# A change to a kernel

A Trainium2 kernel in raw Bass. Each change is traced through the code before it is run; then its result is given, and at the end why.

## The inputs

From the reference program:

~~~python
D_MODEL = 2048
BATCH = 1
SEQ = 256
DEPTH = 1
N_MIXERS = 2
EPS = 1e-6
ML_HEADS = 8
ML_DQK = 128
ML_DV = 256
ML_CHUNK = 64
GATE_CAP = 15.0
SW_HEADS = 32
SW_KV_HEADS = 4
SW_HEAD_DIM = 64
SW_WINDOW = 128
SW_BLOCK = 128
D_FF = 5632
CONV_WIDTH = 3
kernel_name = "hybrid_mlstm_swa_convffn_adaln"
_drawn_inputs = setup_inputs
def setup_inputs(seed: int = 0) -> dict:
    key = jax.random.key(seed)
    ks = jax.random.split(key, 24)
    D, F = D_MODEL, D_FF
    H = ML_HEADS
    ml_in = 2 * H * ML_DQK + 2 * H * ML_DV + 2 * H
    sw_in = (SW_HEADS + 2 * SW_KV_HEADS) * SW_HEAD_DIM
    def nrm(k, shape, scale):
        return jax.random.normal(k, shape, jnp.float32) * scale
    f_bias = jnp.linspace(3.0, 6.0, H, dtype=jnp.float32)
    gate_bias = jnp.concatenate([nrm(ks[4], (H,), 0.1), f_bias + nrm(ks[5], (H,), 0.1)])
    return {
        "x": nrm(ks[0], (BATCH, SEQ, D), 1.0),
        "c": nrm(ks[1], (BATCH, D), 1.0),
        "l0_w_mod": nrm(ks[2], (D, 6 * D), 0.5 * D ** -0.5),
        "l0_b_mod": nrm(ks[3], (6 * D,), 0.01),
        "l0_w_in": nrm(ks[6], (D, ml_in), D ** -0.5),
        "l0_gate_bias": gate_bias,
        "l0_h_norm": 1.0 + nrm(ks[7], (H * ML_DV,), 0.02),
        "l0_w_out": nrm(ks[8], (H * ML_DV, D), (H * ML_DV) ** -0.5),
        "l0_w_up": nrm(ks[9], (D, 2 * F), D ** -0.5),
        "l0_conv_w": nrm(ks[10], (CONV_WIDTH, 2 * F), CONV_WIDTH ** -0.5),
        "l0_conv_b": nrm(ks[11], (2 * F,), 0.01),
        "l0_w_down": nrm(ks[12], (F, D), F ** -0.5),
        "l1_w_mod": nrm(ks[13], (D, 6 * D), 0.5 * D ** -0.5),
        "l1_b_mod": nrm(ks[14], (6 * D,), 0.01),
        "l1_w_qkv": nrm(ks[15], (D, sw_in), D ** -0.5),
        "l1_q_norm": 1.0 + nrm(ks[16], (SW_HEAD_DIM,), 0.02),
        "l1_k_norm": 1.0 + nrm(ks[17], (SW_HEAD_DIM,), 0.02),
        "l1_sinks": nrm(ks[18], (SW_HEADS,), 1.0),
        "l1_w_out": nrm(ks[19], (SW_HEADS * SW_HEAD_DIM, D), (SW_HEADS * SW_HEAD_DIM) ** -0.5),
        "l1_w_up": nrm(ks[20], (D, 2 * F), D ** -0.5),
        "l1_conv_w": nrm(ks[21], (CONV_WIDTH, 2 * F), CONV_WIDTH ** -0.5),
        "l1_conv_b": nrm(ks[22], (2 * F,), 0.01),
        "l1_w_down": nrm(ks[23], (F, D), F ** -0.5),
    }
def setup_inputs(seed=0):
    import zlib
    import numpy as np
    out = dict(_drawn_inputs(seed))
    spreads = {}
    factors = {'l0_b_mod': 4.938, 'l0_h_norm': 78.974, 'l0_conv_b': 87.613}
    for name, (base, spread) in spreads.items():
        noise = np.random.default_rng([zlib.crc32(name.encode()), seed]).standard_normal(out[name].shape)
        drawn = base * np.exp(spread * noise) if base else spread * noise
        out[name] = __import__('jax').numpy.asarray(drawn.astype(out[name].dtype))
    for name, factor in factors.items():
        out[name] = (out[name] * factor).astype(out[name].dtype)
    return out
~~~

## The kernel

This version passes the check below. Parts that the changes do not touch are left out, as marked.

~~~python
import concourse.bass as bass
from concourse import mybir
from contextlib import ExitStack
def hybrid_mlstm_convffn_adaln_kernel(nc, x_d, c_d, w_mod, b_mod, w_in, gate_bias, h_norm, w_out,
                                      w_up, conv_w, conv_b, w_down, out_d):
    f32 = mybir.dt.float32
    f32r = mybir.dt.float32r
    ALU = mybir.AluOpType
    ACT = mybir.ActivationFunctionType
    ds = bass.ds
    P = 128
    SEQ, D = x_d.shape[1], x_d.shape[2]
    TB = SEQ // P
    KT = D // P
    H = gate_bias.shape[0] // 2
    DV = h_norm.shape[0] // H
    DK = (w_in.shape[1] - 2 * H * DV - 2 * H) // (2 * H)
    F = w_down.shape[0]
    FT = F // P
    COL_K, COL_V, COL_O, COL_G = H * DK, 2 * H * DK, 2 * H * DK + H * DV, 2 * H * DK + 2 * H * DV
    EPS, GATE_CAP = 1e-6, 15.0
    QUARTER = 512
    UNIT = D
    HALF = UNIT // 2
    MASKED = 1e4
    assert (TB, KT, DK, DV, H) == (2, 16, 128, 256, 8) and FT == 44
    K_FIRST = 6
    PAIRS = (K_FIRST // 2, (KT - K_FIRST) // 2)
    PASS = ([("V", j) for j in range(4)] + [("O", j) for j in range(4)]
            + [("K", 0), ("K", 1), ("Q", 0), ("Q", 1)],
            [("K", 0), ("K", 1), ("Q", 0), ("Q", 1)]
            + [(kind, j) for j in range(4) for kind in "VO"])
    STRIPS = len(PASS[0])
    V_PASS1 = STRIPS * PAIRS[0]
    V_VO = V_PASS1 + 4 * PAIRS[1]
    V_OUT = V_PASS1 + STRIPS * PAIRS[1]
    STRIP_COL = {"K": COL_K, "Q": 0, "V": COL_V, "O": COL_O}
    U_OUT = V_OUT // 2
    CHUNKS = [16, 16, 12]
    U_UP, U_DOWN, u = [], [], U_OUT + 16
    for n in CHUNKS:
        U_UP.append(u)
        U_DOWN.append(u + 2 * n)
        u += 3 * n
    N_UNITS = u
    F_TILE = [0, 16, 32]
    OUT_ORDER = [(0, 0), (0, 1), (0, 2), (1, 0), (1, 1), (1, 2), (0, 3), (1, 3)] \
        + [(q, g) for q in (2, 3) for g in range(4)]
    PAIR0 = F_TILE
    C_SH1, C_SC1, C_G1, C_SH2, C_SC2, C_G2 = (D * n for n in range(6))
    MOD_ORDER = [C_SC1, C_SH1, C_G1, C_SC2, C_SH2, C_G2]
    M0_COLS, M1_COLS = K_FIRST * P, (KT - K_FIRST) * P
    MODS_ALONE = 2 * KT
    MOD_SLOT = [V_PASS1 + p for p in (5, 7, 8, 10, 12, 13, 15, 17, 18)] \
        + [V_VO + e for e in (0, 1, 3, 4, 6, 8, 9, 11, 13, 14, 16, 18, 19, 21, 23, 24, 26, 28, 29, 31, 33, 34,
                              36, 38)] \
        + [V_OUT + f for f in (2, 4, 5, 7, 9, 10, 12, 13, 15, 17, 19, 21, 23, 26, 28)]
    assert len(MOD_SLOT) == 3 * KT
    MOD_WIDE = 2 * KT
    WIDE_LOADS = KT // 4
    MOD_LOAD = [V_PASS1 + 5, V_PASS1 + 6] + [max(V_PASS1 + 6, p + 11) for p in MOD_SLOT[:MOD_WIDE]] \
        + [V_OUT + 11, V_OUT + 11] + [max(V_OUT + 11, p + 11) for p in MOD_SLOT[MOD_WIDE:-4]]
    E_SCORES, E_PV, E_HT, E_HEAD = 6, 10, 14, 5
    E_GATE = 19
    ROW_KB = (96, 97, 98, 99, 100, 102, 111, 112)
    KQ_TURN = [PAIRS[1] * (s + 1) + 1 for s in range(4)]
    KQ_COPY = [r + 2 for r in KQ_TURN]
    with ExitStack() as ctx:
        def sem(name):
            return ctx.enter_context(nc.semaphore(name))
        KB = 1024
        BASE = (nc.sbuf_base + 63) // 64 * 64
        def place(name, shape, offset, dt=f32):
            return nc.alloc_sbuf_tensor_at(name, shape, dt, offset=BASE + offset)
# ... lines 75 to 82 left out
        m_bc = [place(f"m_bc{h}", [P, SEQ], ROW_KB[h] * KB) for h in range(H)]
# ... lines 84 to 86 left out
        hm_full = place("hm_full", [P, KT, 2, SEQ], 120 * KB)
        xnT = hm_full[:, :, 1, :]
        mod_wide = place("mod_wide", [P, 2, D], 136 * KB)
        o_acc = place("o_acc", [P, H, TB, DV], 152 * KB)
        o_hi = place("o_hi", [P, KT * SEQ], 152 * KB, f32r)
        act_hi = place("act_hi", [P, 16 * SEQ], 152 * KB, f32r)
        xn0 = place("xn0", [P, TB, D], 152 * KB)
        v = place("v", [P, H, TB, DV + 1], 168 * KB)
        o_lo = place("o_lo", [P, KT * SEQ], 168 * KB, f32r)
        act_lo = place("act_lo", [P, 16 * SEQ], 168 * KB, f32r)
        V_END = 168 * KB + 4 * H * TB * (DV + 1)
        kq = place("kq", [P, 2 * H, SEQ], V_END)
        sq_junk = place("sq_junk", [P, TB * QUARTER], 185 * KB)
        kq_rows = kq[:].rearrange("p f (t d) -> p f t d", t=TB)
        ss_quarter = place("ss_quarter", [P, TB, 5], 192 * KB)
        rstd_diag = place("rstd_diag", [P, TB, P], 193 * KB)
        tail = V_END + 16 * KB
        c_rows = place("c_rows", [KT, P], 96 * KB)
        hn_rows = place("hn_rows", [KT, P], 96 * KB + 512)
        cv_rows = place("cv_rows", [2 * FT, 4, P], 97 * KB)
        weights = place("weights", [P, 384], 104 * KB)
        probs = place("probs", [P, 384], 104 * KB + 1536)
        gated = place("gated", [P, TB, DV], 107 * KB)
        o_sig = place("o_sig", [P, TB, DV], 109 * KB)
        h_junk = place("h_junk", [P, TB, DV], 113 * KB)
        a_em = place("a_em", [P, 4, H], 115 * KB)
        f_row = place("f_row", [H, SEQ], 113 * KB)
        th_i = place("th_i", [H, SEQ], 114 * KB)
        neg_lf = place("neg_lf", [H, SEQ], 115 * KB)
        neg_b = place("neg_b", [H, SEQ], 116 * KB)
        a_row = place("a_row", [H, SEQ], 117 * KB)
        neg_m = place("neg_m", [H, SEQ], 118 * KB)
        em_row = place("em_row", [H, SEQ], 119 * KB)
        y_acc = place("y_acc", [P, TB, D], 184 * KB)
        conv_gate = place("conv_gate", [P, 2, SEQ], 80 * KB)
        conv_val = place("conv_val", [P, 2, SEQ], 82 * KB)
        act_full = place("act_full", [P, 2, SEQ], 84 * KB)
        up_sum = place("up_sum", [P, 2, SEQ], 86 * KB)
        ident = place("ident", [P, P], tail)
        ones = place("ones", [P, P], tail + 512)
        mask = place("mask", [P, SEQ], tail + KB)
        wg_hi = place("wg_hi", [P, 2 * H * KT], tail + 2 * KB, f32r)
        wg_lo = place("wg_lo", [P, 2 * H * KT], tail + 3 * KB, f32r)
        wg_raw = place("wg_raw", [P, KT, 2 * H], tail + 5 * KB)
        F_ROW0 = 8 * H
        m_row = place("m_row", [H, SEQ], tail + 5 * KB)
        ones_row = place("ones_row", [H, SEQ], tail + 4 * KB)
        y_tmp = place("y_tmp", [P, TB, QUARTER], tail + 2 * KB)
        cT = place("cT", [P, KT], tail + 6144)
        hnT = place("hnT", [P, KT], tail + 6208)
        cvT = place("cvT", [P, 4 * 2 * FT], tail + 6272)
        scale_p = place("scale_p", [P, KT], tail + 7680)
        shift_p = place("shift_p", [P, KT], tail + 7744)
        small = place("small", [P, 14, TB], tail + 7808)
        (ss, ms, rstd, den_sq, h_ss, h_ms, minus_half) = (small[:, n, :] for n in range(7))
        gate_b, gate_b15 = small[0:H, 11, :], small[0:H, 12, :]
        h_scale = small[:, 13, :]
        ps = ctx.enter_context(nc.psum_tensor("ps", [P, 8, 512], f32))
        m_rows_d = nc.dram_tensor("m_rows", [H, SEQ], f32, kind="Internal").ap()
        c_in, hn_in, cv_in, gb_in = sem("c_in"), sem("hn_in"), sem("cv_in"), sem("gb_in")
        sp_began = sem("sp_began")
        x_in = [sem(f"x_in{t}") for t in range(TB)]
        wg_in = sem("wg_in")
        consts_made = sem("consts_made")
        pool_step = sem("pool_step")
        m0_in = [sem(f"m0_in{s}") for s in range(8)]
        m0_used, m0_summed = sem("m0_used"), sem("m0_summed")
        m1_in = [sem(f"m1_in{s}") for s in range(3)]
        m1_used = sem("m1_used")
        half_in = [sem(f"half_in{s}") for s in range(8)]
        raw_in = [sem(f"raw_in{s}") for s in range(4)]
        raw_done = sem("raw_done")
        w_hi_made = sem("w_hi_made")
        half_done = sem("half_done")
        evac0, seeded, evac1 = sem("evac0"), sem("seeded"), sem("evac1")
        mod_in = [sem(f"mod_in{s}") for s in range(2)]
        wide_in = [sem(f"wide_in{s}") for s in range(2)]
        mod_done = sem("mod_done")
        acc_cleared = sem("acc_cleared")
        acc_first = [sem(f"acc_first{s}") for s in range(2)]
        acc_ready = [sem(f"acc_ready{s}") for s in range(2)]
        colsum_done = sem("colsum_done")
        silu_c = sem("silu_c")
        params_T = sem("params_T")
        params_made = sem("params_made")
        sc_made = sem("sc_made")
        sq_made = sem("sq_made")
        ms_made = sem("ms_made")
        rstd_made = sem("rstd_made")
        xn_made = sem("xn_made")
        xT_ready = sem("xT_ready")
        xT_copied = sem("xT_copied")
        ss_summed, eps_set = sem("ss_summed"), sem("eps_set")
        y_last, z_made, diag_made, rstd_row, t_made = (sem("y_last"), sem("z_made"), sem("diag_made"),
                                                       sem("rstd_row"), sem("t_made"))
        hm_hi_made, hm_scaled, hm_made = sem("hm_hi_made"), sem("hm_scaled"), sem("hm_made")
        wg_hi_made, wg_made = sem("wg_hi_made"), sem("wg_made")
        kqT_ready, kqT_copied = sem("kqT_ready"), sem("kqT_copied")
        g_ready, f_copied = sem("g_ready"), sem("f_copied")
        gb_scaled = sem("gb_scaled")
        th_made, ef_made, lf_made = sem("th_made"), sem("ef_made"), sem("lf_made")
        b_made, a_made, m_made, nm_made, em_made = (sem("b_made"), sem("a_made"), sem("m_made"),
                                                    sem("nm_made"), sem("em_made"))
        aem_ready, aem_made = sem("aem_ready"), sem("aem_made")
        g_summed = sem("g_summed")
        g_copied = sem("g_copied")
        low_taken, up_made, conv_done = sem("low_taken"), sem("up_made"), sem("conv_done")
        y_taken, y_seeded = sem("y_taken"), sem("y_seeded")
# ... lines 195 to 201 stand in the diff
        hT_ready, tanh_made, sig_made = sem("hT_ready"), sem("tanh_made"), sem("sig_made")
        gated_made, o_hi_made, o_made = sem("gated_made"), sem("o_hi_made"), sem("o_made")
        y_scaled = sem("y_scaled")
        x_added = sem("x_added")
        conv_base, tap1_made = sem("conv_base"), sem("tap1_made")
        silu_made, act_hi_made, prod_made = sem("silu_made"), sem("act_hi_made"), sem("prod_made")
        pair_done = sem("pair_done")
        out_stored = sem("out_stored")
        RAW0 = 8
        SUM_BANK = (3, 0)
        def m0_adds(i):
            return (1,) if i % 2 == 0 else (0, 1)
        def m0_added(i):
            return sum(len(m0_adds(j)) for j in range(i + 1)), sum(2 - len(m0_adds(j)) for j in range(i + 1))
        def mod_place(k):
            if MOD_WIDE <= k < 3 * KT:
                j = k - MOD_WIDE
                if j % 4 >= 2:
                    return mod_wide[:, j % 2, :], wide_in[j % 2], j // 4 + 1
                return mod_raw[:, j % 2, :], mod_in[j % 2], MOD_WIDE // 2 + j // 4 + 1
            return mod_raw[:, k % 2, :], mod_in[k % 2], k // 2 + 1 - (WIDE_LOADS if k >= 3 * KT else 0)
        def strip_of(vh):
            n = int(vh >= V_PASS1)
            m, kp = divmod(vh - n * V_PASS1, PAIRS[n])
            return n, n * STRIPS + m, n * PAIRS[0] + kp
        def strip_banks(m):
            return 4 + 2 * (m % 2)
        def strip_sums(n, m):
            kind, j = PASS[n][m - n * STRIPS]
            if kind in "VO":
                buf = v if kind == "V" else o_acc
                return [buf[:, 2 * j:2 * j + 2, t, 0:DV] for t in range(TB)]
            f = (H if kind == "Q" else 0) + 4 * j
            return [kq_rows[:, f:f + 4, t, :] for t in range(TB)]
        def bank_heads(n, m, b):
            heads = 2 if PASS[n][m - n * STRIPS][0] in "VO" else 4
            return ps[:, strip_banks(m) + b, :].rearrange("p (h d) -> p h d", h=heads)
        def head_at(e, offset):
            h, rest = divmod(e - offset, E_HEAD)
            return h if rest == 0 and 0 <= h < H else None
        def wait_from_1(engine, semaphore, count):
            if count > 0:
                engine.wait_ge(semaphore, count)
# ... lines 245 to 340 left out
                  .then_inc(mod_in[0], 16)
            def load_down_chunk(n, first):
                for q in range(first, 4):
                    for r in range(CHUNKS[n] // 4):
                        load(U_DOWN[n] + q * (CHUNKS[n] // 4) + r,
                             b_src(w_down, P * F_TILE[n] + 4 * P * r, QUARTER * q), 4)
            with sp.Fori(0, KT // 2 - 1) as i:
                for r in range(4):
                    if r == 0:
                        load_g2(0, i)
                    load(U_UP[0] + 4 + r,
                         a_src(w_up, 2 * P * (i + 1) + P * (r // 2) + (F if r % 2 else 0)), KT,
                         plus=4 * i)
            load_g2(KT // 2 - 1)
            load_down_chunk(0, 0)
            with sp.Fori(0, CHUNKS[1] // 2) as i:
                for r in range(4):
                    if r == 3:
                        load_g2(KT // 2, i)
                    load_up(1, i, r, 4 * i)
            load_down_chunk(1, 0)
            with sp.Fori(0, CHUNKS[2] // 2) as i:
                for r in range(4):
                    load_up(2, i, r, 4 * i)
            load_down_chunk(2, 0)
            for q in range(4):
                for t in range(TB):
                    sp.wait_ge(x_added, 2 + 2 * (4 + q) + t + 1)
                    sp.dma_start(out_d[0, t * P:(t + 1) * P, q * QUARTER:(q + 1) * QUARTER],
                                 x[:, t, q * QUARTER:(q + 1) * QUARTER]).then_inc(out_stored, 16)
            sp.wait_ge(out_stored, 16 * 4 * TB)
        @block.gpsimd
        def _(pool):
            pool.sem_inc(raw_done, RAW0)
            pool.sem_inc(mod_done, 2)
            pool.sem_inc(y_scaled, 4)
            pool.sem_inc(x_added, 2)
            pool.sem_inc(pair_done, 2)
            nc.gpsimd.memset(ident[:], 0.0).then_inc(pool_step, 1)
            nc.gpsimd.memset(mask[:], 0.0).then_inc(pool_step, 1)
            pool.wait_ge(pool_step, 2)
            nc.gpsimd.affine_select(out=ident[:], in_=ident[:], compare_op=ALU.not_equal, fill=1.0,
                                    base=0, pattern=[[-1, P]], channel_multiplier=1)\
                     .then_inc(consts_made, 1)
            nc.gpsimd.affine_select(out=mask[:, 0:P], in_=mask[:, 0:P], compare_op=ALU.is_ge,
                                    fill=MASKED, base=0, pattern=[[1, P]], channel_multiplier=-1)\
                     .then_inc(consts_made, 1)
            nc.gpsimd.memset(ones[:], 1.0).then_inc(consts_made, 1)
            nc.gpsimd.memset(minus_half, -0.5).then_inc(consts_made, 1)
            def clear_acc(n):
                nc.gpsimd.memset(acc[:, n % 2, :], 0.0).then_inc(acc_cleared, 1)
                pool.wait_ge(acc_cleared, n + 1)
                col = MOD_ORDER[n]
                pool.dma_start(acc[0:1, n % 2, :], b_mod[col:col + D].rearrange("(a n) -> a n", a=1))\
                    .then_inc(acc_ready[n % 2], 16)
            pool.wait_ge(sq_made, TB)
            nc.gpsimd.tensor_scalar(ms, ss, 1.0 / D, EPS, ALU.mult, ALU.add).then_inc(ms_made, 1)
            pool.wait_ge(ms_made, 1)
            nc.gpsimd.tensor_tensor(rstd, ms, minus_half, ALU.pow).then_inc(rstd_made, 1)
            pool.wait_ge(colsum_done, 4)
            clear_acc(2)
            pool.wait_ge(colsum_done, 6)
            clear_acc(3)
            pool.dma_start(wg_raw[:], w_in[:, COL_G:COL_G + 2 * H].rearrange("(k p) n -> p k n", p=P))\
                .then_inc(wg_in, 16)
            pool.wait_ge(wg_in, 16)
            for j in range(4):
                src = wg_raw[:, j // 2 * 8:j // 2 * 8 + 8, j % 2 * H:(j % 2 + 1) * H]
                hi = wg_hi[:, j * 8 * H:(j + 1) * 8 * H].rearrange("p (k h) -> p k h", h=H)
                lo = wg_lo[:, j * 8 * H:(j + 1) * 8 * H].rearrange("p (k h) -> p k h", h=H)
# ... lines 411 to 417 stand in the diff
                pool.wait_ge(tanh_made, h + 1)
                nc.gpsimd.tensor_scalar(o_sig[:], o_sig[:], 0.5, 0.5, ALU.mult, ALU.add)\
                         .then_inc(sig_made, 1)
            nc.gpsimd.memset(v[:, :, :, DV], 1.0).then_inc(v_ones, 1)
            pool.wait_ge(g_ready, 1)
            nc.gpsimd.memset(ones_row[:], 1.0).then_inc(consts_made, 1)
            pool.wait_ge(m_made, 1)
            pool.dma_start(m_rows_d[:, :], m_row[:]).then_inc(m_out, 16)
# ... lines 426 to 431 stand in the diff
            clear_acc(4)
            for h in range(5, H):
                head(h)
            def add_y(i):
                for t in range(TB):
                    pool.wait_ge(y_scaled, 4 + 2 * i + t + 1)
                    part = x[:, t, ds(i * QUARTER, QUARTER)]
                    nc.gpsimd.tensor_tensor(part, part, y_tmp[:, t, :], ALU.add).then_inc(x_added, 1)
            for t in range(TB):
                pool.wait_ge(x_in[t], 32)
            nc.gpsimd.memset(ss_quarter[:, :, 4], EPS).then_inc(eps_set, 1)
            with pool.Fori(0, 3) as i:
                add_y(i)
            pool.wait_ge(colsum_done, 10)
            clear_acc(5)
            pool.wait_ge(ss_summed, 1)
            nc.gpsimd.tensor_tensor(rstd, ms, minus_half, ALU.pow).then_inc(rstd_made, 1)
            for n, tiles in enumerate(CHUNKS):
                with pool.Fori(0, tiles // 2) as i:
                    for k in range(2):
                        pair = F_TILE[n] + k
                        part = ds((2 * i + k) * SEQ, SEQ)
                        pool.wait_ge(silu_made, 2 * i + pair + 1)
                        pool.wait_ge(conv_done, 4 * i + 2 * pair + 2)
                        nc.gpsimd.tensor_tensor(act_full[:, k, :], conv_gate[:, k, :],
                                                conv_val[:, k, :], ALU.mult).then_inc(prod_made, 1)
                        pool.wait_ge(prod_made, 2 * i + pair + 1)
                        pool.wait_ge(act_hi_made, 2 * i + pair + 1)
                        nc.gpsimd.tensor_tensor(act_lo[:, part], act_full[:, k, :],
                                                act_hi[:, part].bitcast(f32), ALU.subtract)\
                                 .then_inc(pair_done, 1)
        @block.scalar
        def _(act):
            def split_hi(v, plus=0):
                if v >= 2 * N_UNITS:
                    return
# ... lines 468 to 486 left out
            def normalise(n):
                act.wait_ge(rstd_made, n + 1)
                for t in range(TB):
                    nc.scalar.activation(xn0[:, t, :], x[:, t, :], ACT.Copy,
                                         scale=rstd[:, t:t + 1]).then_inc(xn_made, 1)
# ... lines 492 to 497 left out
            def modulate_hi(n, first, last):
                for k in range(first, last):
                    nc.scalar.activation(hm_hi[:, k, :], xnT[:, k, :], ACT.Identity,
                                         bias=shift_p[:, k:k + 1], scale=scale_p[:, k:k + 1])\
# ... lines 502 to 528 left out
            def scale_shift(n, count, src, out, plus_one):
                act.wait_ge(colsum_done, count)
                if plus_one:
                    nc.scalar.activation(out, src, ACT.Copy, bias=1.0).then_inc(sc_made, 1)
# ... lines 533 to 579 left out
                if p == V_PASS1 - 2:
                    scale_shift(0, 4, ps[:, SUM_BANK[0], K_FIRST:KT], scale_p[:, K_FIRST:KT], True)
                    scale_shift(1, 6, ps[:, SUM_BANK[1], K_FIRST:KT], shift_p[:, K_FIRST:KT], False)
                    act.wait_ge(sc_made, 4)
                if p >= V_PASS1 - 2:
                    k = K_FIRST + 2 * (p - (V_PASS1 - 2))
                    modulate_hi(0, k, k + 2)
            for p in range(V_PASS1, V_VO):
                slot_hi(p)
                if p == V_PASS1:
                    store_strip(STRIPS - 1)
                    seed_strip(STRIPS + 1)
                elif (p - V_PASS1) % PAIRS[1] == 0:
                    take_strip(STRIPS + (p - V_PASS1) // PAIRS[1] - 1)
                if p - V_PASS1 in KQ_COPY:
                    copy_kqT(KQ_COPY.index(p - V_PASS1))
                k = K_FIRST + 4 + 2 * (p - V_PASS1)
                if k < KT:
                    modulate_hi(0, k, k + 2)
            def copy_g_bc(b, count, bank):
                act.wait_ge(g_summed, count)
                nc.scalar.activation(g_bc[:, b * QUARTER:(b + 1) * QUARTER], ps[:, bank, :],
                                     ACT.Copy).then_inc(g_copied, 1)
            def attend(e):
                if e == 0:
                    act.wait_ge(g_ready, 1)
                    nc.scalar.activation(f_row[:], ps[F_ROW0:F_ROW0 + H, 2, 0:SEQ], ACT.Copy)\
                             .then_inc(f_copied, 1)
                    act.wait_ge(gb_scaled, 1)
                    nc.scalar.activation(th_i[:], ps[0:H, 2, 0:SEQ], ACT.Tanh, bias=gate_b15[:, 0:1],
                                         scale=1.0 / GATE_CAP).then_inc(th_made, 1)
                    act.wait_ge(f_copied, 1)
                    nc.scalar.activation(f_row[:], f_row[:], ACT.Tanh, bias=gate_b15[:, 1:2],
                                         scale=1.0 / GATE_CAP).then_inc(th_made, 1)
                    nc.scalar.preload_act_table_set("natural_log_exp_and_others")
                if e == 1:
                    act.wait_ge(th_made, 2)
                    nc.scalar.activation(f_row[:], f_row[:], ACT.Exp, scale=-GATE_CAP)\
                             .then_inc(ef_made, 1)
                    act.wait_ge(ef_made, 1)
                    act.wait_ge(consts_made, 5)
                    nc.scalar.activation(neg_lf[:], f_row[:], ACT.Ln, bias=ones_row[:, 0:1])\
                             .then_inc(lf_made, 1)
                if e == 2:
                    act.wait_ge(nm_made, 1)
                    nc.scalar.activation(em_row[:], neg_m[:], ACT.Exp).then_inc(em_made, 1)
                if e == 4:
                    nc.scalar.preload_act_table_set("exp_and_others")
                    act.wait_ge(aem_ready, 1)
                    nc.scalar.activation(a_em[:, 0:2, :].rearrange("p a h -> p (a h)"), ps[:, 0, 0:2 * H],
                                         ACT.Copy).then_inc(aem_made, 1)
                    nc.scalar.activation(a_em[:, 2:4, :].rearrange("p a h -> p (a h)"),
                                         ps[:, 0, 2 * H:4 * H], ACT.Square, scale=EPS ** 0.5)\
                             .then_inc(aem_made, 1)
                h = head_at(e, E_PV + 2)
                if h is not None:
                    act.wait_ge(evac1, 2 * (4 + 2 * (h // 2) + 2))
                    wait_from_1(act, gated_made, 2 * h)
                    nc.scalar.activation(o_sig[:], o_acc[:, h, :, :], ACT.Tanh, scale=0.5)\
                             .then_inc(tanh_made, 1)
                h = head_at(e, E_SCORES + 1)
                if h is not None:
                    if h == 0:
                        act.wait_ge(aem_made, 2)
                    wait_from_1(act, probs_made, h)
                    act.wait_ge(m_bc_in[h], 16)
                    nc.scalar.activation(weights[:, P:SEQ], m_bc[h][:, P:SEQ], ACT.Exp,
                                         bias=a_em[:, 0, h:h + 1], scale=-1.0).then_inc(exp_made, 1)
                    act.wait_ge(gaps_made, 2 * h + 2)
                    own = weights[:].rearrange("p (b t) -> p b t", b=3)[:, 0:3:2, :]
                    nc.scalar.activation(own, own, ACT.Exp, scale=-1.0).then_inc(exp_made, 1)
                h = head_at(e, E_PV + 1)
                if h is not None:
                    act.wait_ge(pv_done, h + 1)
                    wait_from_1(act, h_ms_made, 2 * h)
                    nc.scalar.activation(den_sq, ps[:, 2:4, DV], ACT.Square, scale=EPS ** 0.5)\
                             .then_inc(den_sq_made, 1)
                    for t in range(TB):
                        nc.scalar.activation(h_junk[:, t, :], ps[:, 2 + t, 0:DV], ACT.Square,
                                             scale=float(DV) ** -0.5, accum_out=h_ss[:, t:t + 1])\
                                 .then_inc(h_ss_made, 1)
                h = head_at(e, E_HT + 1)
                if h is not None:
                    act.wait_ge(hT_ready, h + 1)
                    for j in range(2):
                        nc.scalar.activation(o_hi[:, (2 * h + j) * SEQ:(2 * h + j + 1) * SEQ],
                                             ps[:, 0, j * SEQ:(j + 1) * SEQ], ACT.Copy,
                                             scale=hnT[:, 2 * h + j:2 * h + j + 1])\
                                 .then_inc(o_hi_made, 1)
                b, rest = divmod(e - E_GATE - 1, E_HEAD)
                if rest == 0 and 0 <= b < 4:
                    act.wait_ge(gaps_made, (4, 8, 10, 12)[b])
                    act.wait_ge(exp_made, (4, 8, 10, 12)[b])
                    copy_g_bc(b, b + 1, 1)
            for p in range(V_VO, V_OUT):
                slot_hi(p)
                if (p - V_VO) % PAIRS[1] == 0:
                    take_strip(STRIPS + 4 + (p - V_VO) // PAIRS[1] - 1)
                if p - V_PASS1 in KQ_COPY:
                    copy_kqT(KQ_COPY.index(p - V_PASS1))
                attend(p - V_VO)
            def squares(q, t):
                act.wait_ge(x_added, 2 + 2 * q + t + 1)
                if q:
                    act.wait_ge(sq_made, TB + 2 * (q - 1) + t + 1)
                nc.scalar.activation(sq_junk[:, t * QUARTER:(t + 1) * QUARTER],
                                     x[:, t, q * QUARTER:(q + 1) * QUARTER], ACT.Square,
                                     scale=float(D) ** -0.5, accum_out=ss_quarter[:, t, q:q + 1])\
                         .then_inc(sq_made, 1)
            def take_z(q):
                act.wait_ge(xT_ready, KT // 2 + q + 1)
                if q == 2:
                    act.wait_ge(mod_done, 2 + 3 * KT)
                for j in range(4):
                    k = 4 * q + j
                    nc.scalar.activation(xnT[:, k, :],
                                         ps[:, 2 + j // 2, (j % 2) * SEQ:(j % 2 + 1) * SEQ],
                                         ACT.Copy, scale=scale_p[:, k:k + 1]).then_inc(z_made, 1)
            for f in range(33):
                if f == 31:
                    squares(3, 0)
                if f == 32:
                    squares(3, 1)
                    take_z(3)
                    scale_shift(4, 12, ps[:, 1, 0:KT], shift_p[:], False)
                    act.wait_ge(sc_made, 6)
                slot_hi(V_OUT + f)
                if f == 0:
                    take_strip(2 * STRIPS - 1)
                attend(V_OUT + f - V_VO)
                if f == 13:
                    scale_shift(3, 10, ps[:, 1, 0:KT], scale_p[:], True)
# ... lines 712 to 719 left out
            for k in range(KT):
                act.wait_ge(t_made, k + 1)
                nc.scalar.activation(hm_hi[:, k, :], xnT[:, k, :], ACT.Identity,
                                     bias=shift_p[:, k:k + 1]).then_inc(hm_hi_made, 1)
# ... lines 724 to 739 left out
            for n, tiles in enumerate(CHUNKS):
                with act.Fori(0, tiles // 2) as i:
                    for r in range(4):
# ... lines 743 to 759 left out
                        nc.scalar.activation(dst, up_sum[:, r % 2, :], ACT.Identity,
                                             bias=cvT[:, ds(col + 3 * 2 * FT, 1)],
                                             scale=cvT[:, ds(col + 2 * 2 * FT, 1)])\
# ... lines 763 to 785 left out
        def _(dve):
            def split_lo(v, plus=0):
# ... lines 788 to 790 left out
                nc.vector.tensor_tensor(w_lo[:, v % 4, :],
                                        raw[:, v // 2 % 4, (v % 2) * HALF:(v % 2 + 1) * HALF],
                                        w_hi[:, v % 4, :].bitcast(f32), ALU.subtract)\
# ... lines 794 to 827 left out
            def modulate_lo(n, first, last):
                for k in range(first, last):
# ... lines 830 to 832 left out
                             .then_inc(hm_scaled, 1)
                    dve.wait_ge(hm_scaled, n * KT + k + 1)
                    nc.vector.tensor_tensor(hm_lo[:, k, :], xnT[:, k, :],
                                            hm_hi[:, k, :].bitcast(f32), ALU.subtract)\
                             .then_inc(hm_made, 1)
            for n in range(2):
                nc.vector.memset(acc[:, n, :], 0.0).then_inc(acc_cleared, 1)
            dve.wait_ge(gb_in, 32)
            nc.vector.tensor_scalar(gate_b15, gate_b, 1.0 / GATE_CAP, None, ALU.mult)\
                     .then_inc(gb_scaled, 1)
            dve.wait_ge(params_made, 1)
            for i in range(16):
                add_m0(i)
            split_lo(0)
            split_lo(1)
            dve.wait_ge(sc_made, 2)
            dve.wait_ge(xT_copied, K_FIRST // 2)
            for g in range(K_FIRST // 2):
                modulate_lo(0, 2 * g, 2 * g + 2)
                if g == 1:
                    split_lo(2)
            dve.wait_ge(xT_copied, KT // 2)
            for p in range(V_PASS1):
                split_lo(p + 3)
                if 1 <= p <= 2 * KT:
                    add_m1(p - 1)
                if p >= V_PASS1 - 2:
                    if p == V_PASS1 - 2:
                        dve.wait_ge(sc_made, 4)
                    k = K_FIRST + 2 * (p - (V_PASS1 - 2))
                    modulate_lo(0, k, k + 2)
            for p in range(V_PASS1, V_VO):
                split_lo(p + 3)
                k = K_FIRST + 4 + 2 * (p - V_PASS1)
                if k < KT:
                    modulate_lo(0, k, k + 2)
                add_due_mods(p)
            def attend(e):
                if e == 1:
                    dve.wait_ge(lf_made, 1)
                    dve.wait_ge(consts_made, 5)
                    nc.vector.tensor_tensor_scan(neg_b[:], ones_row[:], neg_lf[:], 0.0, ALU.mult,
                                                 ALU.add).then_inc(b_made, 1)
                    dve.wait_ge(b_made, 1)
                    nc.vector.scalar_tensor_tensor(out=a_row[:], in0=th_i[:], scalar=GATE_CAP,
                                                   in1=neg_b[:], op0=ALU.mult, op1=ALU.add)\
                             .then_inc(a_made, 1)
                    dve.wait_ge(a_made, 1)
                    nc.vector.tensor_tensor_scan(m_row[:], a_row[:], a_row[:], 0.0, ALU.max, ALU.max)\
                             .then_inc(m_made, 1)
# ... lines 883 to 902 stand in the diff
                    dve.wait_ge(scores_made, h + 1)
                    wait_from_1(dve, pv_done, h)
                    nc.vector.scalar_tensor_tensor(out=probs[:], in0=ps[:, 1, 0:SEQ + P],
                                                   scalar=float(DK) ** -0.5, in1=weights[:],
                                                   op0=ALU.mult, op1=ALU.mult).then_inc(probs_made, 1)
                h = head_at(e, E_PV + 2)
                if h is not None:
                    dve.wait_ge(den_sq_made, h + 1)
                    dve.wait_ge(h_ss_made, 2 * h + 2)
                    wait_from_1(dve, h_scale_made, h)
                    for t in range(TB):
                        nc.vector.scalar_tensor_tensor(out=h_ms[:, t:t + 1], in0=den_sq[:, t:t + 1],
                                                       scalar=a_em[:, 2 + t, h:h + 1],
                                                       in1=h_ss[:, t:t + 1], op0=ALU.max, op1=ALU.add)\
                                 .then_inc(h_ms_made, 1)
                h = head_at(e, E_PV + 3)
                if h is not None:
                    dve.wait_ge(h_scale_made, h + 1)
                    dve.wait_ge(sig_made, h + 1)
                    wait_from_1(dve, hT_ready, h)
                    for t in range(TB):
                        nc.vector.scalar_tensor_tensor(out=gated[:, t, :], in0=ps[:, 2 + t, 0:DV],
                                                       scalar=h_scale[:, t:t + 1], in1=o_sig[:, t, :],
                                                       op0=ALU.mult, op1=ALU.mult)\
                                 .then_inc(gated_made, 1)
                h = head_at(e, E_HT + 1)
                if h is not None:
                    dve.wait_ge(o_hi_made, 2 * h + 2)
                    for j in range(2):
                        k = 2 * h + j
                        nc.vector.scalar_tensor_tensor(out=o_lo[:, k * SEQ:(k + 1) * SEQ],
                                                       in0=ps[:, 0, j * SEQ:(j + 1) * SEQ],
                                                       scalar=hnT[:, k:k + 1],
                                                       in1=o_hi[:, k * SEQ:(k + 1) * SEQ].bitcast(f32),
                                                       op0=ALU.mult, op1=ALU.subtract)\
                                 .then_inc(o_made, 1)
            for p in range(V_VO, V_OUT):
                split_lo(p + 3)
                attend(p - V_VO)
# ... lines 942 to 998 left out
            def shift_lo(k):
                dve.wait_ge(hm_hi_made, KT + k + 1)
                nc.vector.scalar_tensor_tensor(out=hm_lo[:, k, :], in0=xnT[:, k, :],
                                               scalar=shift_p[:, k:k + 1], in1=hm_hi[:, k, :].bitcast(f32),
                                               op0=ALU.add, op1=ALU.subtract).then_inc(hm_made, 1)
# ... lines 1004 to 1060 left out
        def _(pe):
# ... lines 1062 to 1174 left out
            pe.wait_ge(consts_made, 4)
# ... lines 1176 to 1226 left out
            last.then_inc(g_ready, 1)
            def attend(e):
# ... lines 1229 to 1238 left out
                h = head_at(e, E_HT)
                if h is not None:
                    pe.wait_ge(gated_made, 2 * h + 2)
                    if h == 0:
                        pe.wait_ge(aem_made, 2)
# ... lines 1244 to 1250 left out
                h = head_at(e, E_PV)
                if h is not None:
                    pe.wait_ge(probs_made, h + 1)
# ... lines 1254 to 1262 left out
                if rest == 0 and 0 <= b < 4:
                    pe.wait_ge(mod_done, 2 + KT)
                    pe.wait_ge(probs_made, b + 3)
                    gate_row(2, b, 1)
                h = head_at(e, E_SCORES)
                if h is not None:
                    if h == 0:
                        pe.wait_ge(kqT_copied, 8)
                    wait_from_1(pe, probs_made, h)
# ... lines 1272 to 1390 left out
~~~

## The check

Each version is built for the chip and then run in the instruction-level simulator with its race detector on. The run must end, and the outputs must be finite and agree with the reference within bounds. A version can fail by a data race, a semaphore race, a deadlock, NaN or inf, wrong values, a read of memory that it has not written, or a refusal by the build. The simulator fills memory that was never written with NaN and refuses most reads of bytes that still belong to an earlier tile.

## Change 1, to the kernel above

~~~diff
--- before.py
+++ after.py
@@ -195,7 +195,7 @@
         m_out, v_ones = sem("m_out"), sem("v_ones")
         m_bc_in = [sem(f"m_bc_in{h}") for h in range(H)]
         scores_made = sem("scores_made")
-        gaps_made = sem("gaps_made")
+        gaps_made, gaps_open = sem("gaps_made"), sem("gaps_open")
         exp_made, probs_made, pv_done = sem("exp_made"), sem("probs_made"), sem("pv_done")
         den_sq_made, h_ss_made, h_ms_made = sem("den_sq_made"), sem("h_ss_made"), sem("h_ms_made")
         h_scale_made = sem("h_scale_made")
@@ -411,7 +411,20 @@
                 nc.gpsimd.tensor_copy(hi, src).then_inc(wg_hi_made, 1)
                 pool.wait_ge(wg_hi_made, j + 1)
                 nc.gpsimd.tensor_tensor(lo, src, hi.bitcast(f32), ALU.subtract).then_inc(wg_made, 1)
+            def gaps(h):
+                if h == 0:
+                    pool.wait_ge(aem_made, 2)
+                pool.wait_ge(m_bc_in[h], 16)
+                wait_from_1(pool, probs_made, h)
+                for t in range(TB):
+                    own = weights[:, 2 * t * P:(2 * t + 1) * P]
+                    nc.gpsimd.tensor_scalar(own, m_bc[h][:, t * P:(t + 1) * P], a_em[:, t, h:h + 1], None,
+                                            ALU.subtract).then_inc(gaps_open, 1)
+                    pool.wait_ge(gaps_open, 2 * h + t + 1)
+                    nc.gpsimd.tensor_tensor(own, own, mask[:, 0:P], ALU.max).then_inc(gaps_made, 1)
             def head(h):
+                if h + 1 < H:
+                    gaps(h + 1)
                 pool.wait_ge(h_ms_made, 2 * h + 2)
                 wait_from_1(pool, gated_made, 2 * h)
                 nc.gpsimd.tensor_tensor(h_scale, h_ms, minus_half, ALU.pow).then_inc(h_scale_made, 1)
@@ -426,6 +439,7 @@
             pool.wait_ge(m_out, 16)
             for h in range(H):
                 pool.dma_start(m_bc[h][:], m_rows_d[h, :].partition_broadcast(P)).then_inc(m_bc_in[h], 16)
+            gaps(0)
             for h in range(5):
                 head(h)
             pool.wait_ge(g_summed, 4)
@@ -883,20 +897,6 @@
                     dve.wait_ge(m_made, 1)
                     nc.vector.tensor_tensor(neg_m[:], neg_b[:], m_row[:], ALU.subtract)\
                              .then_inc(nm_made, 1)
-                h = head_at(e, E_SCORES + 1)
-                if h is not None:
-                    if h == 0:
-                        dve.wait_ge(aem_made, 2)
-                    dve.wait_ge(m_bc_in[h], 16)
-                    wait_from_1(dve, probs_made, h)
-                    nc.vector.scalar_tensor_tensor(out=weights[:, 0:P], in0=m_bc[h][:, 0:P],
-                                                   scalar=a_em[:, 0, h:h + 1], in1=mask[:, 0:P],
-                                                   op0=ALU.subtract, op1=ALU.max)\
-                             .then_inc(gaps_made, 1)
-                    nc.vector.scalar_tensor_tensor(out=weights[:, SEQ:SEQ + P], in0=m_bc[h][:, P:SEQ],
-                                                   scalar=a_em[:, 1, h:h + 1], in1=mask[:, 0:P],
-                                                   op0=ALU.subtract, op1=ALU.max)\
-                             .then_inc(gaps_made, 1)
                 h = head_at(e, E_SCORES + 2)
                 if h is not None:
                     dve.wait_ge(exp_made, 2 * h + 2)
~~~

### Trace

1. The diff, hunk by hunk.
 - Semaphores: `gaps_open` is added beside `gaps_made`.
 - Pool: `gaps(h)` is defined. It reads `m_bc[h]`, `a_em[:, t, h]` and `mask[:, 0:P]`, writes `weights` columns 0:128 and 256:384, and increments `gaps_open` and `gaps_made`. `head(h)` now begins with `gaps(h + 1)` for h < 7.
 - Pool: `gaps(0)` is placed after the eight broadcast DMAs.
 - DVE: the block at `E_SCORES + 1` goes, with two `scalar_tensor_tensor` ops, the waits `aem_made` 2, `m_bc_in[h]` 16 and `probs_made` h, and two `gaps_made` increments.
 - No PSUM bank is touched.

2. Semaphore supply. The printed list holds somewhat over a hundred semaphores, against the 256 on the core, of which some are reserved. One more fits.

3. Indices. `weights[:, 2 * t * P:(2 * t + 1) * P]` gives 0:128 for t=0 and 256:384 for t=1, the same two blocks as before. `m_bc[h][:, t * P:(t + 1) * P]` gives 0:128 and 128:256, and `a_em[:, t, h:h + 1]` gives rows 0 and 1. The old `(m_bc - a) max mask` is now a subtract stored as fp32, then a max. A max does not round, so the values are equal. All shapes are [128,128].

4. Legality on Pool. Every operand is fp32 in SBUF, and the scalar is a [P,1] column. `tensor_scalar` with `None` as second scalar has the form already used for `gate_b15`, there on DVE. Pool already runs two-op `tensor_scalar`, and `tensor_tensor` with SUBTRACT, ADD and `pow`; subtract and max are plain elementwise work. The GPSIMD page of the Trainium skill bars only PSUM, which is absent here. No printed line offers a ground for refusal.

5. Read after write inside `gaps`. Does the max read `own` before the subtract lands? Before it stands `pool.wait_ge(gaps_open, 2 * h + t + 1)`. For h=0 the values are 1, 2; for h=3 they are 7, 8; for h=7 they are 15, 16. Two increments per head make these exact, and only Pool increments this semaphore.

6. Inputs of `gaps(0)`. `m_bc[0]` comes from a DMA, closed by `pool.wait_ge(m_bc_in[h], 16)`. `a_em` rows 0:2 are written by ACT with the first `aem_made` increment, and the wait for 2 covers it. `mask` was written by Pool's own `affine_select`, and Pool has no direct wait on `consts_made`. Is that read ordered? DVE at e=1 waits `consts_made` 5. The printed increments are two selects, `ones`, `minus_half` and `ones_row`, five in all, so 5 needs every one. DVE then makes `b_made`, `a_made`, `m_made` and `nm_made`. Pool itself waits `m_made` 1 before the row DMA, so the mask is finished by then.

7. Overwriting `weights`. For h≥1, Pool waits `probs_made` h. The DVE op behind that increment reads all 384 columns, and it came after `exp_made` 2(h-1)+2, hence after both ACT exps of head h-1. For h=1 this means `probs_made` 1 and `exp_made` 2. The subtract of the new head therefore meets no reader or writer of the old one. ACT's middle exp writes 128:256, disjoint from Pool's blocks.

8. First write of the 104 KB region. Pool may now write it before DVE reaches e=7. Could an earlier user remain? ACT already writes the middle of the same tile after only `aem_made` and `m_bc_in[0]`, and Pool has the same gates. DVE work up to `nm_made` precedes `em_made`, and ACT's `a_em` copies follow that exp on ACT's own queue. The placements in lines 75 to 82 and 84 to 86 are left out, so a neighbour starting exactly in Pool's blocks cannot be excluded from print. DVE's printed work between e=2 and e=7 is `split_lo` on `w_lo`, plus whatever lines 942 to 998 hold.

9. Consumers. ACT's `own` exp waits `gaps_made` 2h+2, with two increments per head as before: 2, 8 and 16 for heads 0, 3 and 7. Each increment sits on the max, so both blocks are final.

10. `copy_g_bc` waits `gaps_made` (4, 8, 10, 12), which fits reuse of `m_bc` rows 0-1, 2-3, 4 and 5. Could `gaps_made` 4 arrive while the subtract of head 1 still reads `m_bc[1]`? The max carrying increment 4 is behind `gaps_open` 4, which is that subtract's completion. The new two-step form keeps the old meaning.

11. Waits removed from DVE. `aem_made` 2 protected the later read of `a_em[:, 2 + t, h]` at `E_PV + 2`. DVE waits `exp_made` 2h+2 at `E_SCORES + 2`, and ACT waited `aem_made` 2 before those exps. `m_bc_in[h]` is no longer needed for a DVE read, and ACT waits it before the same exp. `probs_made` h guarded `weights`, which DVE now only reads; writes to `probs` remain behind `wait_from_1(dve, pv_done, h)`.

12. Deadlock at the start. `gaps(0)` needs `aem_made` 2 from ACT e=4. The chain is `m_made`, `nm_made`, `em_made`, PE, `aem_ready`; Pool's printed share, `ones_row` and the row DMAs, is issued before `gaps(0)`. `head(0)` then runs `gaps(1)`, waiting `probs_made` 1 from DVE e=8. That needs `exp_made` 2 (ACT e=7) and so `gaps_made` 2, already given. Next `h_ms_made` 2 comes from DVE e=12.

13. Middle trips. ACT at e=12 waits `gaps_made` 4, given by `gaps(1)` ahead of Pool's `h_ms_made` wait. DVE at e=13 does probs(1) first, then waits `h_scale_made` 1 and `sig_made` 1. Pool supplies both in `head(0)` with no need of probs(1). `head(1)` opens with `gaps(2)` on `probs_made` 2, from the first part of DVE e=13, and its own `gated_made` 2 comes from the second part. If the gaps had followed `h_scale` in `head`, the order would still be open, so this placement has slack.

14. The break between heads 4 and 5. Pool waits `g_summed` 4 after `head(4)`. PE's row b=3 at e=34 waits `probs_made` 6, which DVE makes at e=33 and which needs `gaps_made` 12, that is `gaps(5)`. `gaps(5)` is inside `head(4)`, before the wait, so the circle does not close. `gaps(6)` comes after `clear_acc(4)`; ACT wants it at e=37, later than PE e=34 and ACT's copy at e=35, which needs only 12.

15. End. `gaps(7)` lies in `head(6)` on `probs_made` 7, and `head(7)` calls none. Totals are `gaps_made` 16 and `gaps_open` 16. Pool's last read of `m_bc[7]` precedes `gaps_made` 16, ACT's last exp and DVE's last probs, so later users of those rows stay ordered behind DVE or ACT.

16. Weighing. No fault was found. The riskiest new access is Pool's subtract into `weights` one head ahead, closed by `wait_from_1(pool, probs_made, h)`. The riskiest wait is `g_summed` 4, closed by `gaps(h + 1)` standing first in `head`. The unprinted placements leave a small remainder. The forecast is that the version should pass.

Verdict before the run: it passes the check (chance of passing: 91 in 100).

### Result

The version was refused by the build.

~~~text
AssertionError: tensor_tensor on nc.gpsimd: max with in0 dt.float32, in1 dt.float32 and out dt.float32 has no Pool-engine datapath: with a floating-point out the Pool engine runs only pow, or add, subtract and mult on floating-point inputs (neuron-cc: NCC_IBIR766 "the Pool engine only supports pow/add/subtract/mult for float TensorTensor", or NCC_IXCG966 / NCC_IXCG083 when in0 is a 32- or 64-bit integer); use nc.vector.tensor_tensor
  line 1388, in kernel: hybrid_mlstm_convffn_adaln_kernel(nc, *args)
  line 372, in hybrid_mlstm_convffn_adaln_kernel: @block.gpsimd
  line 442, in _: gaps(0)
  line 424, in gaps: nc.gpsimd.tensor_tensor(own, own, mask[:, 0:P], ALU.max).then_inc(gaps_made, 1)
~~~

## Trying a fix

The message refuses a `tensor_tensor` with `max` on `nc.gpsimd` because `in0`, `in1` and `out` are float32: with a floating-point output Pool runs only pow, add, subtract and mult. Its line 424, reached from `gaps(0)` at line 442, is the `ALU.max` that change 1 moved off DVE. Step 4 took that op as legal. The `tensor_scalar` subtract above it was accepted. A repair can keep the masking on Pool with a permitted op. `mask[:, 0:P]` is 0 on kept places, where the running maximum `m_row` is at least `a_row`, so the max changes nothing beyond rounding. Elsewhere it is 1e4. The gap there exceeds -(15 + 256 * 15) = -3855, since `m_row` starts at 0.0 and both gates are capped at 15. Adding the mask therefore leaves at least 6145, whose negated exp is 0. No other printed Pool op uses a float `tensor_tensor` max.

~~~diff
--- before.py
+++ after.py
@@ -422,5 +422,5 @@
                                             ALU.subtract).then_inc(gaps_open, 1)
                     pool.wait_ge(gaps_open, 2 * h + t + 1)
-                    nc.gpsimd.tensor_tensor(own, own, mask[:, 0:P], ALU.max).then_inc(gaps_made, 1)
+                    nc.gpsimd.tensor_tensor(own, own, mask[:, 0:P], ALU.add).then_inc(gaps_made, 1)
             def head(h):
                 if h + 1 < H:
~~~

Float add is on the message's list, so the build should accept the line. Kept places add 0 exactly, and masked places still give an exp of 0. Losing the clamp at 0 can show only as rounding near the diagonal, and the middle block never had a clamp. Operands, waits and counts stay as they were. What remains is an ordering fault that the refusal hid, or a neighbour of `weights` in left-out lines; both look unlikely. Chance of passing: 88 in 100.

The patched version passed the check.

The pass confirms that float add builds on Pool and that masking by sum meets the bounds; the patched version was not run on a chip. The patch cures the fault and gives up only the clamp at 0. "at least 6145" is a hair too high: ln(1 + exp(15)) slightly exceeds 15, which shifts 256 terms by under 0.001 in all. "near the diagonal" is too narrow: the gap is about 0 on every kept place where `a_row` of the key still equals the running maximum, however far from the diagonal. Sending the max to `nc.vector` would hand part of the work back to DVE.

## Why change 1 failed

The deciding rule is the one in the build's message: what a Pool `tensor_tensor` may compute depends on the ALU operation and the dtypes together. Before the change this max did not fall under that rule, because it was `op1=ALU.max` of an `nc.vector.scalar_tensor_tensor` on DVE. Only that half of the split instruction was at fault; the subtract in `tensor_scalar` was accepted.

On a chip. The build refuses this version, so no program exists and nothing reaches a chip.

The trace in hindsight. Step 4 went wrong. It said "subtract and max are plain elementwise work" and "The GPSIMD page of the Trainium skill bars only PSUM". It thus took the absence of a printed ban as permission for every ALU op.

The Trainium skill, in the engine selection table of its GPSIMD Engine Reference, advises VectorE for elementwise add, mul and max. That is advice on which engine to choose, and it does not show that Pool can run every one of these ops.

The printed code gave a prompt to ask. Pool's printed float `tensor_tensor` ops were `pow`, add, subtract and mult, and `ALU.max` occurred only on DVE. The step listed three of these and then admitted max without a precedent.

The deciding counts in steps 5, 13 and 14 hold, and the patched version kept them and passed. They do not bear on a refusal.

To carry over. When an elementwise op moves from `nc.vector` to `nc.gpsimd`, check the ALU operation together with its dtypes: by the message, a float-output Pool `tensor_tensor` takes only pow, add, subtract and mult. A fused two-op DVE instruction that is split for Pool needs this check for each half.
